# Two-layer transformer forward pass with gated scan, attention and feed-forward blocks

A Trainium2 kernel in raw Bass, and a series of changes to it. Each change is traced through the code, then its result is given.

The kernel runs the phases in `ph` one after another, each as a loop over weight blocks that the sync engine loads into five `w_raw` slots. The scalar engine rounds each block into `w_hi`, the vector and GpSimd engines each subtract half of it into `w_lo`, and the tensor engine multiplies both parts with the activations into PSUM banks. The scalar engine copies the cross half of a bank into `cross`, and the vector engine adds the two halves into `work` or `G`; into the residual `hT` it adds both halves straight from the bank. Counting semaphores order every step: `landed`, `hi_done`, `lo_dve`, `lo_pool` and `w_used` follow the blocks, `cross_ready` and `acc_free` follow the tiles, and named semaphores follow the steps of the heads. `Link` and `mark` make an engine wait for its own instruction before the next one uses the result.

## The inputs

The reference program's inputs, by name, type and shape:

~~~text
x: float32 [1, 256, 2048]
w_in: float32 [1, 2048, 11264]
lb_logits: float32 [2, 1024]
hg_norm_w: float32 [1, 128]
rel_bias: float32 [1, 16, 513]
w_branch_a: float32 [1, 1024, 2048]
w_branch_b: float32 [1, 1024, 2048]
w_out: float32 [1, 2048, 2048]
norm_mix_w: float32 [1, 2048]
norm_mlp_w: float32 [1, 2048]
w_up: float32 [1, 2048, 8192]
w_down: float32 [1, 8192, 2048]
norm_final_w: float32 [2048]
norm_mix_2: float32 [1, 2048]
w_in_2: float32 [1, 2048, 9216]
gm_ln_g_2: float32 [1, 1024]
gm_ln_b_2: float32 [1, 1024]
gm_w_s_2: float32 [1, 8, 128, 128]
gm_b_s_2: float32 [1, 8, 128]
na_rpb_2: float32 [1, 16, 15, 31]
w_branch_2: float32 [1, 2048, 2048]
w_out_2: float32 [1, 2048, 2048]
norm_ffn_2: float32 [1, 2048]
w_up_2: float32 [1, 2048, 11008]
conv_k_2: float32 [1, 3, 11008]
conv_b_2: float32 [1, 11008]
w_down_2: float32 [1, 5504, 2048]
norm_final_2: float32 [2048]
~~~

## The kernel

This version passes the check below. Parts that the changes do not touch are left out, as marked.

~~~python
from contextlib import ExitStack
import concourse.bass as bass
import numpy as np
from concourse import mybir
F32 = mybir.dt.float32
F32R = mybir.dt.float32r
BF16 = mybir.dt.bfloat16
ALU = mybir.AluOpType
ACT = mybir.ActivationFunctionType
AX_X = mybir.AxisListType.X
ds = bass.ds
P = 128
T = 256
NT = T // P
D = 2048
KD = D // P
HEADS = 8
WIDTH = HEADS * P
FF1 = 4 * D // P
FF2 = 5504 // P
N_REL = 513
RPB_R, RPB_C = 15, 31
AT_SCALE = 64 ** -0.5
HG_SCALE = P ** -0.5
MASKED = -3.0e38
RMS_EPS = 1e-6
LN_EPS = 1e-5
NREL_COLS = 384
RPB_BACK = RPB_R * RPB_C - 1 - (10 * RPB_C + 63 + 15)
SLOTS = 5
REUSE = 4
LEAD = 4
KB = 8
BLOCK = KB * P
class Phase:
    def __init__(self, name, before, iters, blocks, tiles, crosses, shapes=None):
        self.name, self.iters, self.blocks, self.tiles, self.crosses = name, iters, blocks, tiles, crosses
        fives = next(n for n in range(blocks) if (blocks - 5 * n) % 4 == 0)
# ... lines 39 to 47 left out
        self.shapes = shapes or {}
    def block(self, i, b):
        return self.base + self.blocks * i + b
    def tile(self, i, t):
        return self.tbase + self.tiles * i + t
    def cross(self, i, c):
        return self.cbase + self.crosses * i + c
    def slot(self, b):
        return self.slots[b] if b < self.blocks else b - self.blocks
    def landed(self, i, b):
        s = self.slot(b)
        if b < self.blocks:
            return (self.used[s] + self.slots[:b].count(s) + 1) * 16 + self.uses[s] * 16 * i
        return (self.used[s] + self.uses[s] + 1) * 16 + self.uses[s] * 16 * i
    def size(self, b):
        kt, cols = self.shapes.get(b, (KB, P))
        return kt * cols
# ... lines 65 to 77 left out
    def __init__(self, eng, sem):
        self.eng, self.sem, self.base, self.k, self.i, self.per = eng, sem, 0, 0, None, 0
    def __call__(self, ins):
        self.k += 1
        ins.then_inc(self.sem, 1)
        at = self.base + self.k
        self.eng.wait_ge(self.sem, at if self.i is None else self.i * self.per + at)
    def enter(self, i, per):
        self.base, self.k, self.i, self.per = self.base + self.k, 0, i, per
    def leave(self, n):
        assert self.k == self.per, (self.k, self.per)
        self.base, self.k, self.i = self.base + n * self.per, 0, None
# ... lines 90 to 94 left out
):
# ... lines 96 to 98 left out
    with ExitStack() as ctx:
        def sb(name, shape, dt=F32):
            return ctx.enter_context(nc.sbuf_tensor(name, shape, dt))
        def psum(name):
            return ctx.enter_context(nc.psum_tensor(name, [P, 512], F32))
        def sem(name):
            return ctx.enter_context(nc.semaphore(name))
# ... lines 106 to 109 left out
        XU = sb("XU", [P, KD, 2 * T], F32R)
        XY = sb("XY", [P, KD, 2 * T], F32R)
        G = sb("G", [P, 2 * KD, T])
# ... lines 113 to 120 left out
        HS = sb("HS", [P, 4, 4, P])
# ... lines 122 to 129 left out
        AT = sb("AT", [P, 3, P])
# ... lines 131 to 137 left out
        acc = [psum("acc0"), psum("acc1")]
        psE, psA, psT, psS, psX = (psum(n) for n in ("psE", "psA", "psT", "psS", "psX"))
        rpb_back = nc.dram_tensor("rpb_back", (2 * HEADS, RPB_R * RPB_C), F32, kind="Internal").ap()
        C_MIX1, C_MLP1, C_FIN1, C_MIX2, C_FFN2, C_FIN2, C_LB, C_LNG, C_LNB = 0, 16, 32, 48, 64, 80, 96, 112, 120
# ... lines 142 to 144 left out
        def wk(n):
            return work[:, n, 0:T]
        landed = [sem(f"landed{s}") for s in range(SLOTS)]
        hi_done, lo_dve, lo_pool, w_used = sem("hi_done"), sem("lo_dve"), sem("lo_pool"), sem("w_used")
        acc_free, cross_ready = sem("acc_free"), sem("cross_ready")
        dve_step, act_step, pool_step = sem("dve_step"), sem("act_step"), sem("pool_step")
        x_in, c_in, v_in = sem("x_in"), sem("c_in"), sem("v_in")
        h_ready, sq_ready, sq_added, uh_ready, x_ready = (
            sem(n) for n in ("h_ready", "sq_ready", "sq_added", "uh_ready", "x_ready"))
        sq2_ready, sq2_added = sem("sq2_ready"), sem("sq2_added")
        stat_done, rs_ready = sem("stat_done"), sem("rs_ready")
        names = {}
        def S(name):
            if name not in names:
                names[name] = sem(name)
            return names[name]
        CREDIT = REUSE
        TILE_CREDIT = 2
        block = ctx.enter_context(nc.Block())
        def weight_source(name, i, b):
            def part(w, row, ntiles, col, ncols=P):
                n = w.shape[1]
                return w.tensor, row * n + col, [[n, P], [P * n, ntiles], [1, ncols]]
            half = b % 2
            if name == "heads1":
                t = b // 2
                starts = [0, 1, 3, 2, 5, 4, 6]
                col = starts[t] * WIDTH + i * P if t < 7 else (7 * WIDTH + (t - 7) // 2 * D + (t - 7) % 2 * P + i * (2 * P))
                return part(w_in[0], half * BLOCK, KB, col)
            if name == "heads2":
                t = b // 2
                starts = [0, 3, 2, 4]
                col = starts[t] * WIDTH + i * P if t < 4 else (5 * WIDTH + (t - 4) // 2 * D + (t - 4) % 2 * P + i * (2 * P))
                return part(w_in_2[0], half * BLOCK, KB, col)
            if name == "gmv":
                return part(w_in_2[0], half * BLOCK, KB, WIDTH + b // 2 * P)
            if name == "branch1":
                return part((w_branch_a, w_branch_b)[half][0], 0, KB, i * (8 * P) + b // 2 * P)
            if name == "branch2":
                return part(w_branch_2[0], half * BLOCK, KB, i * (8 * P) + b // 2 * P)
            if name in ("out1", "out2"):
                return part((w_out if name == "out1" else w_out_2)[0], half * BLOCK, KB, i * (8 * P) + b // 2 * P)
            if name in ("ffn1", "ffn1last"):
                if b < 2 * KB:
                    return part(w_up[0], half * BLOCK, KB, i * BLOCK + b // 2 * P)
                return part(w_down[0], i * BLOCK, KB, (b - 2 * KB) * P)
            first = 0 if name == "ffn2tail" else (FF2 % KB) * P
            nk = FF2 % KB if name == "ffn2tail" else KB
            if b < 4 * nk:
                return part(w_up_2[0], half * BLOCK, KB, i * BLOCK + first + b // 4 * P + b // 2 % 2 * (FF2 * P))
            if name == "ffn2tail":
                return part(w_down_2[0], 0, nk, (b - 4 * nk) * 2 * P, 2 * P)
            return part(w_down_2[0], i * BLOCK + first, nk, (b - 4 * nk) * P)
        @block.sync
        def _(sp):
            def load(name, p, i, b, source_i):
                kt, ncols = p.shapes.get(b, (KB, P))
                s = p.slot(b)
                tensor, offset, ap = weight_source(name, source_i, b)
                freed = p.block(i, b) - REUSE + 1 + CREDIT
                sp.wait_ge(lo_dve, freed)
                sp.wait_ge(lo_pool, freed)
                sp.dma_start(w_raw[s][:, 0:kt * ncols].rearrange("p (k n) -> p k n", k=kt),
                             bass.AP(tensor=tensor, offset=offset, ap=ap)).then_inc(landed[s], 16)
            xn = Gf[:, 0:NT * D].rearrange("p (a n) -> p a n", a=NT)
            for a in range(NT):
                sp.dma_start(xn[:, a, :], x[0, a * P:(a + 1) * P, :]).then_inc(x_in, 16)
            def side(name, i, b):
                if name == "heads1" and b == 6:
                    offset = sp.snap(i * (2 * N_REL) + 1)
                    sp.wait_ge(S("scores_read1"), i * 2)
                    sp.dma_start(bias[:, :, :], bass.AP(tensor=rel_bias.tensor, offset=offset,
                                                        ap=[[1, P], [N_REL, 2], [1, NREL_COLS]])).then_inc(S("bias1_in"), 16)
                if name == "ffn1last" and b == 0:
                    sp.dma_start(Gf[:, 0:WIDTH].rearrange("p (g q) -> p g q", g=HEADS),
                                 gm_w_s_2[0].rearrange("g p q -> p g q")).then_inc(S("ws_in"), 16)
                    sp.dma_start(HS[:, 2:4, :, :].rearrange("p a b c -> p (a b c)"),
                                 bass.AP(tensor=gm_b_s_2.tensor, offset=0, ap=[[0, P], [1, WIDTH]])).then_inc(S("bs_in"), 16)
                    sp.dma_start(kTop[:, 0:64], window).then_inc(S("bs_in"), 16)
                if name == "gmv" and b == 0:
                    sp.wait_ge(S("rpb_out"), 16)
                if name == "heads2" and b == 6:
                    offset = sp.snap(i * (2 * RPB_R * RPB_C) + RPB_BACK)
                    sp.wait_ge(S("scores_read2"), i * 2)
                    for r in range(2):
                        for h in range(2):
                            sp.dma_start(
                                bias[64 * r:64 * r + 64, h, :].rearrange("p (j k) -> p j k", k=64),
                                bass.AP(tensor=rpb_back.tensor,
                                        offset=offset + (h * RPB_R * RPB_C + r * RPB_C),
                                        ap=[[1, 64], [RPB_C, 6], [1, 64]])).then_inc(S("bias2_in"), 16)
            for name, p in ph.items():
                if p.iters == 1:
                    base = {"ffn1last": FF1 // KB - 1, "ffn2last": FF2 // KB - 1}.get(name, 0)
                    for b in range(p.blocks):
                        load(name, p, 0, b, base)
                        side(name, 0, b)
                else:
                    with sp.Fori(0, p.iters) as i:
                        for b in range(p.blocks):
                            load(name, p, i, b, i)
                            side(name, i, b)
            sp.wait_ge(S("out_done"), 16 * 2 * NT)
        @block.tensor
        def _(pe):
            def products(p, i, b, bank, X, k0, first, last, nk=KB, col=0, width=P):
                s = p.slot(b)
                hi = w_hi[s][:, 0:nk * width].rearrange("p (k n) -> p k n", k=nk)
                lo = w_lo[s][:, 0:nk * width].rearrange("p (k n) -> p k n", k=nk)
                if col == 0:
                    pe.wait_ge(lo_dve, p.block(i, b) + 1 + CREDIT)
                    pe.wait_ge(lo_pool, p.block(i, b) + 1 + CREDIT)
                for k in range(nk):
                    nc.tensor.matmul(bank[:, :], hi[:, k, col:col + P], X[:, k0 + k, :],
                                     start=first and k == 0, stop=False, skip_group_check=True)
                    done = nc.tensor.matmul(bank[:, 0:T], lo[:, k, col:col + P], X[:, k0 + k, 0:T],
                                            start=False, stop=last and k == nk - 1, skip_group_check=True)
                if col + P == width:
                    done.then_inc(w_used, 1)
            def bank_free(p, i, t):
                pe.wait_ge(acc_free, p.tile(i, t) - 1 + TILE_CREDIT)
            def rms_sum(n, count, source=0, dst=psS):
                nc.tensor.matmul(dst[:, 0:T], ones[:, :], sqacc[:, source, :], start=True, stop=True).then_inc(stat_done, 1)
            pe.wait_ge(c_in, 16)
            pe.wait_ge(v_in, 16 * 11)
            nc.tensor.transpose(psT[:, 0:P], Gf[:, 4096:4096 + P], ident[:, :]).then_inc(S("vec_full"), 1)
            for t in range(4):
                done = nc.tensor.transpose(psX[:, t * 2 * FF2:(t + 1) * 2 * FF2],
                                           Gf[0:2 * FF2, 4224 + t * P:4224 + (t + 1) * P], ident[0:2 * FF2, 0:2 * FF2])
            done.then_inc(S("conv_full"), 1)
            pe.wait_ge(x_in, 16 * NT)
            xn = Gf[:, 0:NT * D].rearrange("p (a n) -> p a n", a=NT)
            banks = [psE, psA]
            for j in range(0, KD, 2):
                n = j // 2
                if n >= 2:
                    pe.wait_ge(h_ready, 2 * n - 2)
                for jj in range(2):
                    for a in range(NT):
                        done = nc.tensor.transpose(banks[n % 2][:, (jj * NT + a) * P:(jj * NT + a + 1) * P],
                                                   xn[:, a, (j + jj) * P:(j + jj + 1) * P], ident[:, :])
                done.then_inc(S("xt_full"), 1)
            pe.wait_ge(sq_added, KD)
            rms_sum(0, KD)
            p = ph["heads1"]
            def in_tiles(p, i, X, after, bank_of):
                for b in range(p.blocks):
                    t = b // 2
                    if b % 2 == 0:
                        bank_free(p, i, t)
                        if p.name == "heads1" and t == 0:
                            pe.wait_ge(S("o_rstd"), i)
                    products(p, i, b, bank_of(t), X, KB * (b % 2), b % 2 == 0, b % 2 == 1)
                    for job in after.get(b, []):
                        job(i)
            def transpose_pair(src, wait_name, full_name, read=None):
                def job(i):
                    if read is not None:
                        pe.wait_ge(S(read), i + 1)
                    pe.wait_ge(S(wait_name), i + 1)
                    for a in range(NT):
                        done = nc.tensor.transpose(psT[:, a * P:(a + 1) * P], src[:, a * P:(a + 1) * P], ident[:, :])
                    done.then_inc(S(full_name), 1)
                return job
            def decays(k):
                a, h = divmod(k, 2)
                def job(i):
                    if k == 0:
                        pe.wait_ge(S("lg_lo_ready"), i + 1)
                    else:
                        pe.wait_ge(S("decay_exp"), i * 4 + k)
                    rhs = sums[:, 4 * h + a:4 * h + a + 4, :]
                    nc.tensor.matmul(psE[:, :], lg_hi[:, a, :], rhs, start=True, stop=False)
                    nc.tensor.matmul(psE[:, :], lg_lo[:, a, :], rhs, start=False, stop=True).then_inc(S("decay_full"), 1)
                return job
# ... lines 320 to 334 left out
            def tile_pairs(i):
                pe.wait_ge(S("psA_read"), i * 4 + 4)
                nc.tensor.matmul(psA[:, 0:P], kTop[:, :], HS[:, 1, 3, :], start=True, stop=True).then_inc(S("top_full"), 1)
            def scan_out(i):
                pe.wait_ge(S("AT_ready"), i + 1)
                pe.wait_ge(S("top_copied"), i + 1)
                pe.wait_ge(S("v_ready"), i + 1)
                nc.tensor.matmul(psE[:, 0:T], v_nat[:, 0, :], AT[:, 0:2, :], start=True, stop=False, skip_group_check=True)
                nc.tensor.matmul(psE[:, P:T], v_nat[:, 1, :], AT[:, 2, :], start=False, stop=True,
                                 skip_group_check=True).then_inc(S("o_full"), 1)
            def scan_rms(i):
                pe.wait_ge(S("o_sq"), i + 1)
                nc.tensor.matmul(psE[:, 0:T], ones[:, :], wk(4), start=True, stop=True).then_inc(S("o_sum"), 1)
# ... lines 348 to 360 left out
            def prob_transposes(h, x):
                parts = [(0, 0), (0, 1), (1, 1)] if x == 1 else [(0, 0), (0, 1), (1, 0), (1, 1)]
                def job(i):
                    pe.wait_ge(S(f"probs_ready{x}"), i * 2 + 2)
                    pe.wait_ge(S(f"av_ready{x}") if h == 0 else S(f"pT_ready{x}"), i + 1 if h == 0 else i * 2 + 1)
                    for n, (k, q) in enumerate(parts):
                        done = nc.tensor.transpose(psT[:, n * P:(n + 1) * P], probs[:, q, h, k * P:(k + 1) * P], ident[:, :])
                    done.then_inc(S(f"pT_full{x}"), 1)
                return job
# ... lines 370 to 401 left out
            def branches(name, n_y):
                p = ph[name]
                X = XY if name == "branch1" else XU
                x = name[-1]
                pe.wait_ge(S(f"ya_ready{x}"), HEADS)
                pe.wait_ge(S(f"yb_ready{x}"), HEADS)
                with pe.Fori(0, p.iters) as i:
                    for b in range(p.blocks):
                        bank_free(p, i, b)
                        products(p, i, b, acc[b % 2], X, KB * (b % 2), True, True)
            def out_projection(name):
                p = ph[name]
                X = XU if name == "out1" else XY
                pe.wait_ge(S(f"m_ready{name[-1]}"), KD)
                with pe.Fori(0, p.iters) as i:
                    for b in range(p.blocks):
                        if b % 2 == 0:
                            bank_free(p, i, b // 2)
                        products(p, i, b, acc[b // 2 % 2], X, KB * (b % 2), b % 2 == 0, b % 2 == 1)
# ... lines 421 to 425 left out
            def ffn1(p, i, n):
                for b in range(2 * KB):
                    if b % 2 == 0:
                        bank_free(p, i, b // 2)
                    products(p, i, b, acc[b // 2 % 2], XY, KB * (b % 2), b % 2 == 0, b % 2 == 1)
                pe.wait_ge(S("act1_ready"), (n + 1) * KB)
                for b in range(2 * KB, p.blocks):
                    bank_free(p, i, b - KB)
                    products(p, i, b, acc[b % 2], XU, 0, True, True)
# ... lines 435 to 461 left out
            def mix(i):
                pe.wait_ge(S("vn_ready"), i + 1)
                for n in range(NT):
                    done = nc.tensor.matmul(psA[:, n * P:(n + 1) * P], v_nat[:, n, :],
                                            HS[:, 0:2, :, :].rearrange("p a b c -> p (a b c)")[:, ds(i * P, P)],
                                            start=True, stop=True)
                done.then_inc(S("mix_full"), 1)
# ... lines 469 to 506 left out
            def output_transposes(j):
                pe.wait_ge(S("hw_ready"), j + 1)
                bank = (psE, psA)[j % 2]
                if j >= 2:
                    pe.wait_ge(S("out_copied"), j - 1)
                for a in range(NT):
                    done = nc.tensor.transpose(bank[:, a * P:(a + 1) * P], sqb[:, j % 2, a * P:(a + 1) * P], ident[:, :])
                done.then_inc(S("outT_full"), 1)
# ... lines 515 to 524 left out
        def _(act):
            link = Link(act, act_step)
            act.dma_start(ident[:, :], identity).then_inc(c_in, 16)
            for n, v in enumerate((norm_mix_w, norm_mlp_w, norm_final_w, norm_mix_2, norm_ffn_2, norm_final_2)):
                src = v[0] if len(v.shape) == 2 else v
                act.dma_start(Gf[16 * n:16 * n + 16, 4096:4096 + P], src.rearrange("(j p) -> j p", p=P)).then_inc(v_in, 16)
            act.dma_start(Gf[96:112, 4096:4096 + P], lb_logits.rearrange("l (j p) -> (l j) p", p=P)).then_inc(v_in, 16)
            act.dma_start(Gf[112:120, 4096:4096 + P], gm_ln_g_2[0].rearrange("(j p) -> j p", p=P)).then_inc(v_in, 16)
            act.dma_start(Gf[120:128, 4096:4096 + P], gm_ln_b_2[0].rearrange("(j p) -> j p", p=P)).then_inc(v_in, 16)
            act.dma_start(Gf[0:2 * FF2, 4224:4224 + 3 * P].rearrange("j (t p) -> j t p", t=3),
                          conv_k_2[0].rearrange("t (j p) -> j t p", p=P)).then_inc(v_in, 16)
            act.dma_start(Gf[0:2 * FF2, 4224 + 3 * P:4224 + 4 * P], conv_b_2[0].rearrange("(j p) -> j p", p=P)).then_inc(v_in, 16)
            act.dma_start(hgw, hg_norm_w.rearrange("a p -> p a")).then_inc(S("hgw_in"), 16)
            act.dma_start(Gf[:, 4736:4736 + 9 * P], range_sums).then_inc(S("sums_in"), 16)
            act.dma_start(Gf[:, 5888:5888 + 9 * P], pair_masks).then_inc(S("masks_in"), 16)
            rpb_in = Gf[0:2 * HEADS, 7040:7040 + RPB_R * RPB_C]
            rpb_turned = Gf[0:2 * HEADS, 7552:7552 + RPB_R * RPB_C]
            act.dma_start(rpb_in, na_rpb_2[0].rearrange("h r c -> h (r c)")).then_inc(S("rpb_in"), 16)
            def round_block(p, i, b):
                c = b + LEAD
                if p is last_phase and c >= p.blocks:
                    return
                s, n = p.slot(c), (p.size(c) if c < p.blocks else BLOCK)
                act.wait_ge(landed[s], p.landed(i, c))
                act.wait_ge(w_used, p.block(i, b) + 1)
                act.activation(w_hi[s][:, 0:n], w_raw[s][:, 0:n], ACT.Copy).then_inc(hi_done, 1)
            def copy_cross(p, i, c, b, bank):
                act.wait_ge(w_used, p.block(i, b) + 1)
                act.activation(cross[:, c % 2, :], bank[:, T:2 * T], ACT.Copy).then_inc(cross_ready, 1)
            def rstd(dst, src, width, eps, tmp, done):
                link(act.activation(tmp, src, ACT.Ln, bias=eps, scale=1.0 / width))
                act.activation(dst, tmp, ACT.Exp, scale=-0.5).then_inc(done, 1)
            act.wait_ge(lo_dve, CREDIT)
            for b in range(LEAD):
                act.wait_ge(landed[b], 16)
                act.activation(w_hi[b][:, :], w_raw[b][:, :], ACT.Copy).then_inc(hi_done, 1)
            act.wait_ge(S("sums_in"), 16)
            link(act.activation(sums[:, :, :].rearrange("p a b -> p (a b)"), Gf[:, 4736:4736 + 9 * P], ACT.Copy))
            act.wait_ge(S("masks_in"), 16)
            link(act.activation(masks[:, :, :].rearrange("p a b -> p (a b)"), Gf[:, 5888:5888 + 9 * P], ACT.Copy))
            act.wait_ge(S("rpb_in"), 16)
            act.activation(rpb_turned, Gf[0:2 * HEADS, 7040 + RPB_R * RPB_C - 1:7039:-1], ACT.Copy).then_inc(S("rpb_turned"), 1)
            act.wait_ge(S("rpb_turned"), 1)
            act.dma_start(rpb_back, rpb_turned).then_inc(S("rpb_out"), 16)
            act.wait_ge(S("lb_max"), 1)
            act.activation(lbt[:, 0:16], lbt[:, 0:16], ACT.Exp).then_inc(S("lb_exp"), 1)
# ... lines 571 to 577 left out
            rstd(rs[:, :], psS[:, 0:T], D, eps_rms, rs1[:, :], rs_ready)
            def sigmoid_of(n, wait_name, done_name, i):
                act.wait_ge(S(wait_name), i + 1)
                act.activation(wk(4), wk(n), ACT.Sigmoid).then_inc(S(done_name), 1)
            def softmax_exp(a, nk, x, i):
                act.wait_ge(S(f"max_ready{x}"), i * 2 + a + 1)
                for h in range(2):
                    ins = act.activation(probs[:, a, h, 0:nk], probs[:, a, h, 0:nk], ACT.Exp,
                                         bias=soft[:, 1, a, h:h + 1], accum_out=soft[:, 2, a, h:h + 1])
                    ins.then_inc(S(f"exp_done{x}"), 1)
            def evac_pT(h, x, i):
                n = 3 if x == 1 else 4
                act.wait_ge(S(f"pT_full{x}"), i * 2 + h + 1)
                if h == 1:
                    act.wait_ge(S(f"attended{x}"), i * 2 + 1)
                act.activation(pT[:, 0:n, :], psT[:, 0:n * P], ACT.Copy).then_inc(S(f"pT_ready{x}"), 1)
            def high_of_attention(x, i, X):
                act.wait_ge(S(f"attended{x}"), i * 2 + 2)
                act.activation(X[:, ds(i + HEADS, 1), 0:T], psS[:, 0:T].rearrange("p (a t) -> p a t", a=1),
                               ACT.Copy).then_inc(S(f"ybh_ready{x}"), 1)
            def gates_sigmoid(x, i):
                act.wait_ge(S(f"gates_z{x}"), i + 1)
                act.activation(G[:, ds(i * 4, 4), :], G[:, ds(i * 4, 4), :], ACT.Sigmoid).then_inc(S(f"gates_ready{x}"), 1)
            p = ph["heads1"]
            with act.Fori(0, p.iters) as i:
                link.enter(i, 1)
                for b in range(p.blocks):
                    round_block(p, i, b)
                    t = b // 2
                    if b % 2:
                        copy_cross(p, i, t, b, psE if t == 0 else acc[(t - 1) % 2])
                    if b == 1:
                        sigmoid_of(2, "hq_z", "hq_sig", i)
                    if b == 3:
                        act.wait_ge(S("q_ready"), i + 1)
                        sigmoid_of(0, "hf_z", "hf_sig", i)
                    if b == 5:
                        act.wait_ge(S("g_ready"), i + 1)
                        sigmoid_of(3, "hg_z", "hg_sig", i)
                        act.activation(wk(0), wk(0), ACT.Ln).then_inc(S("lg_ready"), 1)
                    if b == 6:
                        act.wait_ge(S("lgT_full"), i + 1)
                        act.activation(lg_hi[:, :, :], psT[:, 0:T], ACT.Copy).then_inc(S("lg_hi_ready"), 1)
                    if b in (8, 10, 12, 14):
                        k = (b - 8) // 2
                        act.wait_ge(S("decay_full"), i * 4 + k + 1)
                        if k:
                            act.wait_ge(S("qE_ready"), i * 4 + k)
                            act.wait_ge(S("kE_ready"), i * 4 + k)
                        act.activation(HS[:, 0, :, :], psE[:, :], ACT.Exp).then_inc(S("decay_exp"), 1)
                    if b == 9:
                        act.wait_ge(S("vT_full"), i + 1)
                        act.activation(v_nat[:, :, :], psT[:, 0:T], ACT.Copy).then_inc(S("v_ready"), 1)
                    if b == 14:
                        act.wait_ge(S("avT_full"), i + 1)
                        act.activation(av_nat[:, :, :], psT[:, 0:T], ACT.Copy).then_inc(S("av_ready1"), 1)
                    if b == 13:
                        softmax_exp(0, P, 1, i)
# ... lines 636 to 666 left out
            def operand_tile(n, X, j, wcol, p, i, t):
                act.wait_ge(acc_free, p.tile(i, t) + 1 + TILE_CREDIT)
                act.wait_ge(sq_added, n)
                act.activation(sqb[:, 0:1, :], hT[:, ds(j, 1), :], ACT.Square).then_inc(sq_ready, 1)
                act.activation(X[:, ds(j, 1), 0:T], hT[:, ds(j, 1), :], ACT.Copy, scale=wcol).then_inc(uh_ready, 1)
            def out_projection(name, X, n0, c0):
                p = ph[name]
                with act.Fori(0, p.iters) as i:
                    for b in range(p.blocks):
                        round_block(p, i, b)
                        if b % 2:
                            j = i * 8 + b // 2
                            operand_tile(n0 * KD + j, X, j, cols[:, ds(j + c0, 1)], p, i, b // 2)
# ... lines 680 to 721 left out
            with act.Fori(0, p.iters) as i:
                for b in range(p.blocks):
# ... lines 724 to 730 left out
                    if b == 4:
                        act.wait_ge(S("vh_full"), i + 1)
                        act.activation(v_nat[:, :, :], psT[:, 0:T], ACT.Copy).then_inc(S("vn_ready"), 1)
                    if b == 6:
                        act.wait_ge(S("ya_z2"), i + 1)
                        act.activation(XU[:, ds(i, 1), 0:T], work[:, 1:2, 0:T], ACT.Copy).then_inc(S("yah_ready2"), 1)
                    if b == 8:
                        act.wait_ge(S("avT_full2"), i + 1)
                        act.activation(av_nat[:, :, :], psT[:, 0:T], ACT.Copy).then_inc(S("av_ready2"), 1)
                    if b == 7:
                        softmax_exp(0, T, 2, i)
# ... lines 742 to 755 left out
            def ffn2(p, i, n, f0, last):
                nk = FF2 % KB if p.name == "ffn2tail" else KB
                for b in range(p.blocks):
                    round_block(p, i, b)
                    if b < 4 * nk and b % 2:
# ... lines 761 to 764 left out
                        act.activation(wk(2 + val), work[:, val, 0:T], ACT.Identity, scale=convc[:, 0, ds(ch, 1)],
                                       bias=convc[:, 3, ds(ch, 1)]).then_inc(S("conv_first"), 1)
                        if val == 0:
                            act.wait_ge(S("gate_conv"), n + t + 1)
# ... lines 769 to 772 left out
                    if last and b >= 4 * nk:
                        j = b - 4 * nk
                        act.wait_ge(acc_free, p.tile(i, 2 * nk + j) + 1 + TILE_CREDIT)
# ... lines 776 to 801 left out
        def _(pool):
            def low_part(p, i, b):
                c = b + LEAD
                if p is last_phase and c >= p.blocks:
                    return
                s, n = p.slot(c), (p.size(c) if c < p.blocks else BLOCK)
                pool.wait_ge(hi_done, p.block(i, c) + 1)
                nc.gpsimd.tensor_tensor(w_lo[s][:, n // 2:n], w_raw[s][:, n // 2:n], w_hi[s][:, n // 2:n].bitcast(F32),
                                        ALU.subtract).then_inc(lo_pool, 1)
            def add_square(n):
                pool.wait_ge(sq_ready, n + 1)
                nc.gpsimd.tensor_tensor(sqacc[:, 0, :], sqacc[:, 0, :], sqb[:, 0, :], ALU.add).then_inc(sq_added, 1)
                pool.wait_ge(sq_added, n + 1)
            def clear_sums():
                nc.gpsimd.memset(sqacc[:, :, :], 0.0).then_inc(S("sums_cleared"), 1)
                cleared[0] += 1
                pool.wait_ge(S("sums_cleared"), cleared[0])
            cleared = [0]
            for n in range(CREDIT):
                nc.gpsimd.memset(ones[:, n * 32:(n + 1) * 32], 1.0).then_inc(lo_pool, 1)
            clear_sums()
            for b in range(LEAD):
                pool.wait_ge(hi_done, b + 1)
                nc.gpsimd.tensor_tensor(w_lo[b][:, BLOCK // 2:], w_raw[b][:, BLOCK // 2:], w_hi[b][:, BLOCK // 2:].bitcast(F32),
                                        ALU.subtract).then_inc(lo_pool, 1)
            for j in range(KD):
                pool.wait_ge(sq_ready, j + 1)
# ... lines 829 to 831 left out
            with pool.Fori(0, p.iters) as i:
                for b in range(p.blocks):
                    low_part(p, i, b)
                    if b in (8, 10, 12, 14):
                        k = (b - 8) // 2
                        pool.wait_ge(S("decay_exp"), i * 4 + k + 1)
                        if k == 0:
                            pool.wait_ge(S("g_ready"), i + 1)
                        else:
                            pool.wait_ge(S("pairs_full"), i * 4 + k)
# ... lines 842 to 844 left out
            def plain(name):
                p = ph[name]
                if p.iters == 1:
                    for b in range(p.blocks):
                        low_part(p, 0, b)
                else:
                    with pool.Fori(0, p.iters) as i:
                        for b in range(p.blocks):
                            low_part(p, i, b)
            def out_projection(name, n0):
                p = ph[name]
                with pool.Fori(0, p.iters) as i:
                    for b in range(p.blocks):
                        low_part(p, i, b)
                        if b % 2:
                            add_square(i * 8 + (n0 * KD + b // 2))
# ... lines 861 to 895 left out
        def _(dve):
            link = Link(dve, dve_step)
            V = nc.vector
            def mark(ins, s, value):
                ins.then_inc(s, 1)
                dve.wait_ge(s, value)
            def low_part(p, i, b):
                c = b + LEAD
                if p is last_phase and c >= p.blocks:
                    return
                s, n = p.slot(c), (p.size(c) if c < p.blocks else BLOCK)
                dve.wait_ge(hi_done, p.block(i, c) + 1)
                V.tensor_tensor(w_lo[s][:, 0:n // 2], w_raw[s][:, 0:n // 2], w_hi[s][:, 0:n // 2].bitcast(F32),
                                ALU.subtract).then_inc(lo_dve, 1)
            def tile_sum(p, i, c, b, t, bank, dst):
                dve.wait_ge(cross_ready, p.cross(i, c) + 1)
                mark(V.tensor_tensor(dst, bank[:, 0:T], cross[:, c % 2, :], ALU.add), acc_free,
                     p.tile(i, t) + 1 + TILE_CREDIT)
            def scaled_tile(p, i, c, b, t, bank, dst, s, value):
                tile_sum(p, i, c, b, t, bank, dst)
                mark(V.tensor_tensor(dst, dst, rs[:, :], ALU.mult), s, value)
            for n, (dst, value) in enumerate(((eps_rms, RMS_EPS), (eps_ln, LN_EPS), (small[:, 3:4], 0.0), (small[:, 4:5], 0.0))):
                V.memset(dst, value).then_inc(lo_dve, 1)
            for n in range(TILE_CREDIT):
                V.memset(small[:, 5 + n:6 + n], 0.0).then_inc(acc_free, 1)
            dve.wait_ge(lo_dve, CREDIT)
            dve.wait_ge(acc_free, TILE_CREDIT)
            for b in range(LEAD):
                dve.wait_ge(hi_done, b + 1)
                V.tensor_tensor(w_lo[b][:, 0:BLOCK // 2], w_raw[b][:, 0:BLOCK // 2], w_hi[b][:, 0:BLOCK // 2].bitcast(F32),
                                ALU.subtract).then_inc(lo_dve, 1)
            dve.wait_ge(S("vec_full"), 1)
            mark(V.tensor_copy(cols[:, :], psT[:, 0:P]), S("cols_ready"), 1)
            link(V.tensor_tensor(lbt[:, 16:24], cols[:, C_LB:C_LB + 8], cols[:, C_LB + 8:C_LB + 16], ALU.max))
# ... lines 930 to 938 left out
            def first_low(j):
                dve.wait_ge(uh_ready, j + 1)
                V.scalar_tensor_tensor(XU[:, j, T:2 * T], hT[:, j, :], cols[:, C_MIX1 + j:C_MIX1 + j + 1],
                                       XU[:, j, 0:T].bitcast(F32), ALU.mult, ALU.subtract).then_inc(x_ready, 1)
# ... lines 943 to 950 left out
            first_low(KD - 1)
            dve.wait_ge(S("conv_full"), 1)
            link(V.tensor_copy(convc[:, :, :], psX[:, 0:8 * FF2].rearrange("p (t j) -> p t j", t=4)))
            def softmax_front(a, nk, x, i):
                dve.wait_ge(S(f"scores_full{x}"), i * 2 + a + 1)
                for h, bank in enumerate((psS, psX)):
                    c1 = P * a + T - 1
                    rel = bias[:, h, c1:(c1 - nk if c1 >= nk else None):-1]
                    link(V.scalar_tensor_tensor(probs[:, a, h, 0:nk], bank[:, 0:nk], AT_SCALE, rel, ALU.mult, ALU.add))
                mark(V.reduce_max(soft[:, 0, a, :], probs[:, a, :, 0:nk], AX_X), S(f"scores_read{x}"), i * 2 + a + 1)
                mark(V.tensor_scalar(soft[:, 1, a, :], soft[:, 0, a, :], -1.0, None, ALU.mult), S(f"max_ready{x}"), i * 2 + a + 1)
            def softmax_back(a, nk, x, i):
                dve.wait_ge(S(f"exp_done{x}"), i * 4 + 2 * a + 2)
                link(V.reciprocal(soft[:, 3, a, :], soft[:, 2, a, :]))
                link(V.tensor_scalar(probs[:, a, 0, 0:nk], probs[:, a, 0, 0:nk], soft[:, 3, a, 0:1], None, ALU.mult))
                mark(V.tensor_scalar(probs[:, a, 1, 0:nk], probs[:, a, 1, 0:nk], soft[:, 3, a, 1:2], None, ALU.mult),
                     S(f"probs_ready{x}"), i * 2 + a + 1)
            def low_of_attention(x, i, X):
                dve.wait_ge(S(f"ybh_ready{x}"), i + 1)
                mark(V.tensor_tensor(X[:, ds(i + HEADS, 1), T:2 * T], psS[:, 0:T].rearrange("p (a t) -> p a t", a=1),
                                     X[:, ds(i + HEADS, 1), 0:T].bitcast(F32), ALU.subtract), S(f"yb_ready{x}"), i + 1)
            p = ph["heads1"]
            dve.wait_ge(rs_ready, 1)
            dve.wait_ge(S("rpb_out"), 16)
            with dve.Fori(0, p.iters) as i:
                link.enter(i, PER_HEADS1)
                for b in range(p.blocks):
                    low_part(p, i, b)
                    t = b // 2
                    bank = psE if t == 0 else acc[(t - 1) % 2]
                    if b == 1:
                        scaled_tile(p, i, 0, b, 0, bank, wk(2), S("hq_z"), i + 1)
                    if b == 2:
                        dve.wait_ge(S("hq_sig"), i + 1)
                        mark(V.scalar_tensor_tensor(wk(2), wk(2), HG_SCALE, wk(4), ALU.mult, ALU.mult), S("q_ready"), i + 1)
                    if b == 3:
                        scaled_tile(p, i, 1, b, 1, bank, wk(0), S("hf_z"), i + 1)
                    if b == 4:
                        dve.wait_ge(S("hf_sig"), i + 1)
                        link(V.tensor_scalar(wk(0), wk(4), omlb[:, ds(i, 1)], lbc[:, ds(i, 1)], ALU.mult, ALU.add))
                        mark(V.tensor_scalar(wk(1), wk(0), -1.0, 1.0, ALU.mult, ALU.add), S("g_ready"), i + 1)
                    if b == 5:
                        scaled_tile(p, i, 2, b, 2, bank, wk(3), S("hg_z"), i + 1)
                    if b == 6:
                        dve.wait_ge(S("hg_sig"), i + 1)
                        link(V.scalar_tensor_tensor(wk(3), wk(3), hgw, wk(4), ALU.mult, ALU.mult))
                        dve.wait_ge(S("lg_hi_ready"), i + 1)
                        mark(V.tensor_tensor(lg_lo[:, :, :], psT[:, 0:T].rearrange("p (a k) -> p a k", a=NT),
                                             lg_hi[:, :, :].bitcast(F32), ALU.subtract), S("lg_lo_ready"), i + 1)
                    if b == 7:
                        scaled_tile(p, i, 3, b, 3, bank, wk(5), S("vi_ready"), i + 1)
                    if b == 8:
                        dve.wait_ge(S("bias1_in"), 16 * i + 16)
                        link(V.memset(bias[0:64, :, P:P + 64], MASKED))
                    if b in (8, 10, 12, 14):
                        k = (b - 8) // 2
                        dve.wait_ge(S("decay_exp"), i * 4 + k + 1)
# ... lines 1008 to 1014 left out
                    if b == 9:
                        scaled_tile(p, i, 4, b, 4, bank, wk(7), S("k_z"), i + 1)
                    if b in (10, 12, 14, 16):
                        k = (b - 10) // 2
# ... lines 1019 to 1085 left out
            def add_to_residual(p, i, b, t, bank, j):
                dve.wait_ge(w_used, p.block(i, b) + 1)
                h = hT[:, ds(j, 1), :]
                link(V.tensor_tensor(h, bank[:, 0:T].rearrange("p (a t) -> p a t", a=1), h, ALU.add))
                mark(V.tensor_tensor(h, bank[:, T:2 * T].rearrange("p (a t) -> p a t", a=1), h, ALU.add), acc_free,
                     p.tile(i, t) + 1 + TILE_CREDIT)
            def low_operand(n, X, j, wcol):
                dve.wait_ge(uh_ready, n + 1)
                mark(V.scalar_tensor_tensor(X[:, ds(j, 1), T:2 * T], hT[:, ds(j, 1), :], wcol,
                                            X[:, ds(j, 1), 0:T].bitcast(F32), ALU.mult, ALU.subtract), x_ready, n + 1)
# ... lines 1096 to 1248 left out
            def copy_out(j):
                dve.wait_ge(S("outT_full"), j + 1)
                o = Gf[:, 0:NT * D].rearrange("p (a n) -> p a n", a=NT)[:, :, j * P:(j + 1) * P]
                mark(V.tensor_copy(o, (psE, psA)[j % 2][:, 0:T].rearrange("p (a n) -> p a n", a=NT)), S("out_copied"), j + 1)
# ... lines 1253 to 1287 left out
_INS = ["x", "w_in", "lb_logits", "hg_norm_w", "rel_bias", "w_branch_a", "w_branch_b", "w_out", "norm_mix_w",
# ... lines 1289 to 1291 left out
def kernel(**inputs):
# ... lines 1293 to 1297 left out
    args = [nc.dram_tensor(n, a.shape, F32, kind="ExternalInput").ap() for n, a in arrays.items()]
    args.append(nc.dram_tensor("out_dram", (1, T, D), F32, kind="ExternalOutput").ap())
# ... lines 1300 to 1303 left out
~~~

## The check

Each version is built for the chip and then run in the instruction-level simulator with its race detector on. The run must end, and the outputs must be finite and agree with the reference within bounds. A version can fail by a data race (a PSUM bank conflict among them), a semaphore race, a deadlock, NaN or inf, wrong values, a read of memory that it has not written, or a refusal by the build. The simulator fills memory that was never written with NaN and refuses most reads of bytes that still belong to an earlier tile.

## Change 1, to the kernel above

~~~diff
--- before.py
+++ after.py
@@ -211,9 +211,8 @@
                 sp.dma_start(xn[:, a, :], x[0, a * P:(a + 1) * P, :]).then_inc(x_in, 16)
             def side(name, i, b):
                 if name == "heads1" and b == 6:
-                    offset = sp.snap(i * (2 * N_REL) + 1)
                     sp.wait_ge(S("scores_read1"), i * 2)
-                    sp.dma_start(bias[:, :, :], bass.AP(tensor=rel_bias.tensor, offset=offset,
+                    sp.dma_start(bias[:, :, :], bass.AP(tensor=rel_bias.tensor, offset=1 + i * (2 * N_REL),
                                                         ap=[[1, P], [N_REL, 2], [1, NREL_COLS]])).then_inc(S("bias1_in"), 16)
                 if name == "ffn1last" and b == 0:
                     sp.dma_start(Gf[:, 0:WIDTH].rearrange("p (g q) -> p g q", g=HEADS),
~~~

The change drops the `sp.snap` of the `rel_bias` offset in `side` and passes the expression `1 + i * (2 * N_REL)` straight to the access pattern. Two things are to be checked: whether the `rel_bias` load evaluates that offset with the current `i` in every `heads1` iteration, and whether the write to `bias` remains ordered after `scores_read1` and before the readers that wait on `bias1_in`.

`i` is the counter of `sp.Fori(0, p.iters)`, and no line of the body assigns it. In the same loop `load` already hands `bass.AP` an unsnapped expression in `i`, `row * n + col`. The new offset is 1 + 1026 * i, the sum that the removed line held, and it is evaluated where the DMA is issued. The farthest element read is offset + 127 + 513 + 383 = 1026 * i + 1024, inside the two rows of 513 that belong to the trip. Each trip therefore reads its own rows.

`sp.wait_ge(S("scores_read1"), i * 2)` still stands before the DMA. In `softmax_front` both reads of `bias` pass through `link`, which waits for their completion, before `reduce_max` adds 1; `a` = 0 and 1 give 2 per trip. The value 2i means that all earlier trips have finished reading. The load adds 16, and the vector engine waits for `16 * i + 16` at `b == 8`, before its `memset` of `bias`. The next load needs 2i + 2, counted after that wait, so one load is in flight and each count is unambiguous.

Verdict: it passes the check.

Result: the version passed the check.

## Change 2, on top of change 1

~~~diff
--- before.py
+++ after.py
@@ -163,12 +163,11 @@
         block = ctx.enter_context(nc.Block())
         def weight_source(name, i, b):
             def part(w, row, ntiles, col, ncols=P):
-                n = w.shape[1]
-                return w.tensor, row * n + col, [[n, P], [P * n, ntiles], [1, ncols]]
+                return w[ds(row, ntiles * P), ds(col, ncols)].rearrange("(k p) n -> p k n", p=P)
             half = b % 2
             if name == "heads1":
                 t = b // 2
-                starts = [0, 1, 3, 2, 5, 4, 6]
+                starts = [1, 0, 3, 2, 5, 4, 6]
                 col = starts[t] * WIDTH + i * P if t < 7 else (7 * WIDTH + (t - 7) // 2 * D + (t - 7) % 2 * P + i * (2 * P))
                 return part(w_in[0], half * BLOCK, KB, col)
             if name == "heads2":
@@ -197,15 +196,13 @@
             return part(w_down_2[0], i * BLOCK + first, nk, (b - 4 * nk) * P)
         @block.sync
         def _(sp):
-            def load(name, p, i, b, source_i):
+            def load(name, p, i, b):
                 kt, ncols = p.shapes.get(b, (KB, P))
                 s = p.slot(b)
-                tensor, offset, ap = weight_source(name, source_i, b)
-                freed = p.block(i, b) - REUSE + 1 + CREDIT
-                sp.wait_ge(lo_dve, freed)
-                sp.wait_ge(lo_pool, freed)
+                sp.wait_ge(lo_dve, p.block(i, b) - REUSE + 1 + CREDIT)
+                sp.wait_ge(lo_pool, p.block(i, b) - REUSE + 1 + CREDIT)
                 sp.dma_start(w_raw[s][:, 0:kt * ncols].rearrange("p (k n) -> p k n", k=kt),
-                             bass.AP(tensor=tensor, offset=offset, ap=ap)).then_inc(landed[s], 16)
+                             weight_source(name, i, b)).then_inc(landed[s], 16)
             xn = Gf[:, 0:NT * D].rearrange("p (a n) -> p a n", a=NT)
             for a in range(NT):
                 sp.dma_start(xn[:, a, :], x[0, a * P:(a + 1) * P, :]).then_inc(x_in, 16)
@@ -223,25 +220,29 @@
                 if name == "gmv" and b == 0:
                     sp.wait_ge(S("rpb_out"), 16)
                 if name == "heads2" and b == 6:
-                    offset = sp.snap(i * (2 * RPB_R * RPB_C) + RPB_BACK)
                     sp.wait_ge(S("scores_read2"), i * 2)
                     for r in range(2):
                         for h in range(2):
                             sp.dma_start(
                                 bias[64 * r:64 * r + 64, h, :].rearrange("p (j k) -> p j k", k=64),
                                 bass.AP(tensor=rpb_back.tensor,
-                                        offset=offset + (h * RPB_R * RPB_C + r * RPB_C),
+                                        offset=i * (2 * RPB_R * RPB_C) + (h * RPB_R * RPB_C + RPB_BACK + r * RPB_C),
                                         ap=[[1, 64], [RPB_C, 6], [1, 64]])).then_inc(S("bias2_in"), 16)
             for name, p in ph.items():
                 if p.iters == 1:
                     base = {"ffn1last": FF1 // KB - 1, "ffn2last": FF2 // KB - 1}.get(name, 0)
                     for b in range(p.blocks):
-                        load(name, p, 0, b, base)
+                        kt, ncols = p.shapes.get(b, (KB, P))
+                        s = p.slot(b)
+                        sp.wait_ge(lo_dve, p.block(0, b) - REUSE + 1 + CREDIT)
+                        sp.wait_ge(lo_pool, p.block(0, b) - REUSE + 1 + CREDIT)
+                        sp.dma_start(w_raw[s][:, 0:kt * ncols].rearrange("p (k n) -> p k n", k=kt),
+                                     weight_source(name, base, b)).then_inc(landed[s], 16)
                         side(name, 0, b)
                 else:
                     with sp.Fori(0, p.iters) as i:
                         for b in range(p.blocks):
-                            load(name, p, i, b, i)
+                            load(name, p, i, b)
                             side(name, i, b)
             sp.wait_ge(S("out_done"), 16 * 2 * NT)
         @block.tensor
@@ -606,12 +607,12 @@
                     if b % 2:
                         copy_cross(p, i, t, b, psE if t == 0 else acc[(t - 1) % 2])
                     if b == 1:
+                        sigmoid_of(0, "hf_z", "hf_sig", i)
+                    if b == 3:
+                        act.wait_ge(S("g_ready"), i + 1)
                         sigmoid_of(2, "hq_z", "hq_sig", i)
-                    if b == 3:
+                    if b == 5:
                         act.wait_ge(S("q_ready"), i + 1)
-                        sigmoid_of(0, "hf_z", "hf_sig", i)
-                    if b == 5:
-                        act.wait_ge(S("g_ready"), i + 1)
                         sigmoid_of(3, "hg_z", "hg_sig", i)
                         act.activation(wk(0), wk(0), ACT.Ln).then_inc(S("lg_ready"), 1)
                     if b == 6:
@@ -978,16 +979,16 @@
                     t = b // 2
                     bank = psE if t == 0 else acc[(t - 1) % 2]
                     if b == 1:
-                        scaled_tile(p, i, 0, b, 0, bank, wk(2), S("hq_z"), i + 1)
+                        scaled_tile(p, i, 0, b, 0, bank, wk(0), S("hf_z"), i + 1)
                     if b == 2:
-                        dve.wait_ge(S("hq_sig"), i + 1)
-                        mark(V.scalar_tensor_tensor(wk(2), wk(2), HG_SCALE, wk(4), ALU.mult, ALU.mult), S("q_ready"), i + 1)
-                    if b == 3:
-                        scaled_tile(p, i, 1, b, 1, bank, wk(0), S("hf_z"), i + 1)
-                    if b == 4:
                         dve.wait_ge(S("hf_sig"), i + 1)
                         link(V.tensor_scalar(wk(0), wk(4), omlb[:, ds(i, 1)], lbc[:, ds(i, 1)], ALU.mult, ALU.add))
                         mark(V.tensor_scalar(wk(1), wk(0), -1.0, 1.0, ALU.mult, ALU.add), S("g_ready"), i + 1)
+                    if b == 3:
+                        scaled_tile(p, i, 1, b, 1, bank, wk(2), S("hq_z"), i + 1)
+                    if b == 4:
+                        dve.wait_ge(S("hq_sig"), i + 1)
+                        mark(V.scalar_tensor_tensor(wk(2), wk(2), HG_SCALE, wk(4), ALU.mult, ALU.mult), S("q_ready"), i + 1)
                     if b == 5:
                         scaled_tile(p, i, 2, b, 2, bank, wk(3), S("hg_z"), i + 1)
                     if b == 6:
~~~

The change expresses weight loads as slices of the weight tensors, drops the `heads2` offset snap, and computes the `hf` tile of `heads1` before the `hq` tile. Two things are to be checked: whether `wk(0)`, `wk(2)` and `wk(4)` are each overwritten only after their earlier readers finish, and whether the slices from `weight_source` address the elements of the former access patterns in every phase.

At `b == 1` the vector engine fills `wk(0)`; the scalar engine waits `hf_z` and writes `wk(4)`. At `b == 2` the vector engine waits `hf_sig` before rewriting `wk(0)`, and adds `g_ready` after its read of `wk(4)`. The scalar engine waits `g_ready` at `b == 3` before `wk(4)` takes the sigmoid of `wk(2)`, and `q_ready` at `b == 5` before the third sigmoid. `Ln` on `wk(0)` follows that `g_ready` wait. The log leaves through `psT`; the vector engine waits `lg_hi_ready` at `b == 6`, ahead of the next trip's `wk(0)`. The PE's `o_rstd` wait before tile 0 puts `scan_rms`, which reads `wk(4)`, ahead of the next sigmoid. The same wait puts the scan's use of the `kE_ready` products ahead of `wk(1)`, now rewritten at `b == 2`. `wk(2)` is filled at `b == 3`, later than before, and rewritten after `hq_sig`. `starts` is swapped along with the destinations, so `wk(0)` holds the gate and `wk(2)` the query.

Element (p, k, n) of the slice lies at (row + 128k + p) * N + col + n, exactly the former `[[n, P], [P * n, ntiles], [1, ncols]]` from `row * n + col`. Single-trip phases still pass `base`, 7 for `ffn1last` and 4 for `ffn2last`. The `heads2` offset regroups the same terms.

Verdict: it passes the check.

Result: the version passed the check.

## Change 3, on top of change 2

~~~diff
--- before.py
+++ after.py
@@ -284,6 +284,12 @@
                         done = nc.tensor.transpose(banks[n % 2][:, (jj * NT + a) * P:(jj * NT + a + 1) * P],
                                                    xn[:, a, (j + jj) * P:(j + jj + 1) * P], ident[:, :])
                 done.then_inc(S("xt_full"), 1)
+            pe.wait_ge(v_in, 16 * 11)
+            nc.tensor.transpose(psT[:, 0:P], Gf[:, 4096:4096 + P], ident[:, :]).then_inc(S("vec_full"), 1)
+            for t in range(4):
+                done = nc.tensor.transpose(psX[:, t * 2 * FF2:(t + 1) * 2 * FF2],
+                                           Gf[0:2 * FF2, 4224 + t * P:4224 + (t + 1) * P], ident[0:2 * FF2, 0:2 * FF2])
+            done.then_inc(S("conv_full"), 1)
             pe.wait_ge(sq_added, KD)
             rms_sum(0, KD)
             p = ph["heads1"]
@@ -971,7 +977,6 @@
                                      X[:, ds(i + HEADS, 1), 0:T].bitcast(F32), ALU.subtract), S(f"yb_ready{x}"), i + 1)
             p = ph["heads1"]
             dve.wait_ge(rs_ready, 1)
-            dve.wait_ge(S("rpb_out"), 16)
             with dve.Fori(0, p.iters) as i:
                 link.enter(i, PER_HEADS1)
                 for b in range(p.blocks):
~~~

The change adds, after the `xt_full` loop, transposes of the vector and convolution regions of `Gf` into `psT` and `psX`, and removes the vector engine's `rpb_out` wait before `heads1`. Two things are to be checked: whether these writes are ordered against the copies into `cols` and `convc`, and whether the DMA reading `rpb_turned` finishes before `heads1` overwrites its bytes in `G`.

The `vec_full` and `conv_full` groups also remain before the `x_in` wait, so the PE now issues each twice. The vector engine still waits `dve.wait_ge(S("vec_full"), 1)` before `cols` and `dve.wait_ge(S("conv_full"), 1)` before `convc`; the first groups meet both, and no printed wait asks for 2. After the last `xt_full` the PE waits only for `v_in` at 176, already reached, and rewrites `psX[:, 0:344]` in four transposes.

The `convc` copy stands after `first_low(KD - 1)`, whose operand 15 comes from the `xt_full` transposes; no wait reaches past them. The copy can read `psX` while the PE writes that bank on the same partitions. The Trainium skill, page "PSUM — Partial Sum Buffer", makes this a collision, equal values or not.

`rpb_turned` occupies columns 7552 to 8016 of `Gf`, and the gate band `G[:, ds(i * 4, 4), :]` at `i` = 7 covers 7168 to 8191. Without the `rpb_out` wait nothing orders the DMA's read before that band is filled. This second fault is met later, because `heads1` follows the `convc` copy on the vector queue.

Verdict: it fails with a data race.

Result: the version failed with a data race.

~~~text
PsumBankConflict: PSUM bank conflict (core 0): DVE READ(psX) and the earlier PE WRITE(psX) both use PSUM bank 6, partitions 0-31, and nothing orders them: the earlier instruction is PE instruction #42 and engine DVE is only synchronized with PE instructions through #37. Two engines may not access one 2048-byte PSUM bank within the same 32-partition quadrant at the same time, reads included and whether or not their bytes overlap (here partitions 0-127 on PE and 0-127 on DVE): the bank is one single-ported RAM per partition and the hardware does not arbitrate. On trn2 the NEFF runs to completion and NRT reports TRAINIUM_NC_ERROR_TYPE_PSUM_COLLISION (NRT_EXEC_COMPLETED_WITH_ERR, code 1004), a colliding read can return corrupted data and a colliding Activation or DVE write is mostly dropped; measured for every pairing of a PE write, an Activation read or write and a DVE read or write in one block, clean across quadrants and across banks. Order the two with a semaphore wait, or put them on different banks. (neuron-cc's scheduler fences such pairs, in a pass concourse does not run; Tile serializes the accesses to each PSUM bank.)
[cut]
~~~
